# A change to a kernel

A Trainium2 kernel in raw Bass. Each change is traced through the code before it is run; then its result is given, and at the end why.

## The inputs

From the reference program:

~~~python
D_MODEL = 1024
BATCH = 1
SEQ = 256
DEPTH = 2
CONV_WIDTH = D_MODEL
CONV_K = 3
POOL_WIDTH = D_MODEL
POOL_GROUPS = 4
POOL_WINDOWS = (2, 4, 8, 16)
N_HEADS = 16
N_KV_HEADS = 4
HEAD_DIM = D_MODEL // N_HEADS
WINDOW = 128
BLOCK = 128
N_BUCKETS = 32
MAX_DISTANCE = 128
N_BRANCHES = 3
D_FF = -(-8 * D_MODEL // (3 * 256)) * 256
EPS = 1e-6
NEG_INF = -1e30
Q_WIDTH = N_HEADS * HEAD_DIM
KV_WIDTH = N_KV_HEADS * HEAD_DIM
IN_SIZES = (CONV_WIDTH, CONV_WIDTH, CONV_WIDTH, POOL_WIDTH, Q_WIDTH, KV_WIDTH, KV_WIDTH,
            D_MODEL, D_MODEL, D_MODEL)
IN_TOTAL = sum(IN_SIZES)
DEPTH_2 = 1
HG_HEADS = 4
HG_HD = 128
HG_WIDTH = HG_HEADS * HG_HD
HG_CHUNK = 64
NSA_HEADS = 8
NSA_KV_HEADS = 2
NSA_HD = 64
NSA_GROUP = NSA_HEADS // NSA_KV_HEADS
NSA_WIDTH = NSA_HEADS * NSA_HD
NSA_KV_WIDTH = NSA_KV_HEADS * NSA_HD
N_BRANCH = 3
CMP_BLOCK = 32
CMP_STRIDE = 16
CMP_HIDDEN = 256
SLC_BLOCK = 64
SLC_TOPK = 16
SLC_Q_CHUNK = 64
WIN = 512
WIN_Q_BLOCK = 128
ROPE_DIM = NSA_HD // 4
def setup_inputs(seed=0):
    out = dict(first_inputs(seed))
    for name, value in second_inputs(seed + 1).items():
        if name != "x":
            out[name + "_2"] = value
    return out
def setup_inputs(seed=0):
    import zlib
    import numpy as np
    out = dict(_drawn_inputs(seed))
    spreads = {}
    factors = {'pool_scale': 4.122,
     'attn_sink': 27.697,
     'g_ffn': 2.9,
     'g_final': 2.683,
     'norm1_g_2': 6.708,
     'hg_norm_g_2': 21.408,
     'q_norm_g_2': 91.269,
     'k_norm_g_2': 29.9,
     'pe_cmp_2': 200.0,
     'norm2_g_2': 19.899,
     'conv_b_2': 20.029}
    for name, (base, spread) in spreads.items():
        noise = np.random.default_rng([zlib.crc32(name.encode()), seed]).standard_normal(out[name].shape)
        drawn = base * np.exp(spread * noise) if base else spread * noise
        out[name] = __import__('jax').numpy.asarray(drawn.astype(out[name].dtype))
    for name, factor in factors.items():
        out[name] = (out[name] * factor).astype(out[name].dtype)
    return out
~~~

## The kernel

This version passes the check below. Parts that the changes do not touch are left out, as marked.

~~~python
from contextlib import ExitStack
import math
import numpy as np
import concourse.bass as bass
from concourse import mybir
F32 = mybir.dt.float32
F32R = mybir.dt.float32r
I32 = mybir.dt.int32
ALU = mybir.AluOpType
ACT = mybir.ActivationFunctionType
AX = mybir.AxisListType
P = 128
T = 256
NT = T // P
D = 1024
KT = D // P
L = 2
H1, KV1, HD = 16, 4, 64
PAIRS1 = H1 // 2
UNITS1 = PAIRS1 * NT
WINDOW = 128
SKEW = 512
FF = 2816
FJ = FF // T
EPS = 1e-6
NEG = -1e30
CHUNK = 2048
RING = 4
DVE_STEPS = 307
SMALL = 9 * 16
F_MIN = 2.0 ** -63
ROUND = 1.5 * 2.0 ** 23
TWO_PI = (6.28125, float(np.float32(1.934051513671875e-3)), 2 * math.pi - 6.28125 - 1.934051513671875e-3)
PI_LOW = 3.1415925
HG = 4
H2 = 8
NCMP = (T - 32) // 16 + 1
UNITS2 = H2 // 2 * NT
NH2 = 20
LEVELS = [1, 2, 4, 8, 16, 32, 64]
PADW = 16
PW = T + 2 * PADW
LAYER_JOBS = (
# ... lines 44 to 50 left out
    + [(n, j) for j in range(FJ) for n in ("gate", "up")]
)
NJOBS = len(LAYER_JOBS)
JOB = {job: k for k, job in enumerate(LAYER_JOBS)}
ACT_JOBS = [x for x in LAYER_JOBS if x[0] in ("q", "k", "v", "kd", "c", "u", "ga", "gp", "gt")]
DVE_JOBS = [x for x in LAYER_JOBS if x[0] in ("x", "b", "wa", "wp", "wt", "gate", "up")]
ATT_FIRST = JOB["kd", 1]
ATT_STEPS = UNITS1 + 3
ADA_FIRST = JOB["wo", 3] - 24
NADA = 48
ADA_L = NADA // L
ADA_C = ADA_L
assert ADA_FIRST >= ATT_FIRST + ATT_STEPS
GATES = [("ga", j) for j in range(4)] + [("gp", j) for j in range(4)] + [("gt", j) for j in range(4)] \
    + [("gate", j) for j in range(FJ)]
def ffn_order(first, second):
    out = []
    for j in range(FJ):
        out += [(first, j), (second, j)]
        if j:
            out.append(("down", j - 1))
    return out + [("down", FJ - 1)]
LAYER_CHUNKS = (
# ... lines 74 to 82 left out
LC = {c: i for i, c in enumerate(LAYER_CHUNKS)}
NLC = len(LAYER_CHUNKS)
BEFORE_NORM = (("wo", 3), ("out", 3))
def last_reads(jobs, chunks, last):
    out = {k: ([], []) for k in range(len(jobs))}
    for k, (name, j) in enumerate(jobs):
        if name in ("gate", "fa") and j >= 2:
            out[k][0].append(chunks["down", j - 2])
        if name == "wp":
            out[k][1].extend([chunks["wp", 0]] if j == 3 else [])
        elif (name, j) in chunks:
            out[k][1].extend([chunks[name, j]] if (name, j) not in BEFORE_NORM else [])
    out[last] = [chunks["down", FJ - 2], chunks["down", FJ - 1]]
    return out
READ_BY = last_reads(LAYER_JOBS, LC, "end")
# ... lines 98 to 106 left out
BC = {c: i for i, c in enumerate(BLOCK2_CHUNKS)}
NCHUNKS = L * NLC + len(BLOCK2_CHUNKS)
# ... lines 109 to 113 left out
    + [(n, j) for j in range(FJ) for n in ("fa", "fv")]
)
BJ = {job: k for k, job in enumerate(BLOCK2_JOBS)}
READ_BY2 = last_reads(BLOCK2_JOBS, BC, "end")
UNSPLIT = [BC["c1k", 0], BC["c1k", 1], BC["c1v", 0], BC["c1v", 1]]
PROJ2 = BJ["hg", 1] + 1
HG_FIRST = BJ["hq", 1]
HG_STEPS = 2 + len(LEVELS)
def columns(widths):
    at, out = 0, {}
    for name, w in widths:
        out[name] = (at, w)
        at += w
    return out, at
PARAMS, NPARAM = columns(
# ... lines 129 to 131 left out
CONSTS, NCONST = columns(
# ... lines 133 to 135 left out
def kernel_body(nc, x_in, stream, ada, params, consts, masks, positions, rel_bias,
                      onehot, inv_count, sink, spread_h, spread_n, bias_rows, out):
    with ExitStack() as ctx:
        def sb(name, shape, dt=F32):
            return ctx.enter_context(nc.sbuf_tensor(name, shape, dt))
        def sem(name):
            return ctx.enter_context(nc.semaphore(name))
# ... lines 143 to 154 left out
        mod = sb("mod", [P, 48])
        cs = sb("cs", [P, 8])
# ... lines 157 to 163 left out
        ARENA = 19712
        arena = sb("arena", [P, ARENA])
        def carver():
            at = [0]
            def carve(*dims):
                n = math.prod(dims)
                a = arena[:, at[0]:at[0] + n]
                at[0] += n
                assert at[0] <= ARENA, at[0]
                if len(dims) == 2:
                    a = a.rearrange("p (a b) -> p a b", a=dims[0])
                elif len(dims) == 3:
                    a = a.rearrange("p (a b c) -> p a b c", a=dims[0], b=dims[1])
                elif len(dims) == 4:
                    a = a.rearrange("p (a b c d) -> p a b c d", a=dims[0], b=dims[1], c=dims[2])
                return a
            return carve
        one = carver()
# ... lines 182 to 184 left out
        kd = one(KV1, T)
        v1 = one(NT, T)
        S1 = one(2, 2, T)
        PT = one(2, 2, T)
        stage = one(2, T)
        tmp = one(2, T)
        pads = one(3, 2 * PW)
        padded = pads[:, 0].rearrange("p (a b) -> p a b", a=2)
        sums = [pads[:, 1 + i].rearrange("p (a b) -> p a b", a=2) for i in range(2)]
        upad = sums[0][:, :, 0:T + 2]
        y1 = sums[1][:, :, 0:T]
        ada_ring = one(2, KT * P)
        ada_acc = one(2, P)
        onehot_sb = qT.rearrange("p a b -> p (a b)")[0:33, 0:512]
        sink_sb = small[:, 0:H1]
        ones_col = small[:, 48:49]
        mx, sm, nm, es, rs, rd = (small[:, 16 + 4 * i:20 + 4 * i].rearrange("p (a b) -> p a b", a=2)
                                  for i in range(6))
        two = carver()
        hsig = two(HG, T)
        hk = two(HG, T)
        hq = two(HG, T)
# ... lines 207 to 214 left out
        AT = two(HG, 2, P)
        AO = two(HG, P)
# ... lines 217 to 228 left out
        Z = two(2, 8 * 2, 2 * NCMP)
# ... lines 230 to 238 left out
        SC = rot_flat[:, 2048:2048 + 4 * NCMP].rearrange("p (u h n) -> p u h n", u=2, h=2)
# ... lines 240 to 245 left out
        psum = ctx.enter_context(nc.psum_tensor("psum", [P, 8, 512], F32))
        bank = [psum[:, i, :] for i in range(8)]
        hsig2 = hv2
        bias_dram = nc.dram_tensor("bias_by_distance", (H1 * P * (SKEW + 1),), F32, kind="Internal").ap()
        def hid_psum(kv):
            return bank[kv].rearrange("p (a b) -> p a b", a=8)[:, 0:2, 0:2 * NCMP]
        def stat(i, row):
            return st[:, i % 2, 6 * row:6 * row + 6]
        def prmc(name, a=0, n=None):
            at, w = PARAMS[name]
            return prm[:, at + a:at + (w if n is None else a + n)]
        def cc(name, a=0, n=None):
            at, w = CONSTS[name]
            return cst[:, at + a:at + (w if n is None else a + n)]
# ... lines 260 to 266 left out
        ada_loaded = [sem("ada_loaded0"), sem("ada_loaded1")]
# ... lines 268 to 280 left out
        act_evac = sem("act_evac")
# ... lines 282 to 308 left out
        ada_summed = sem("ada_summed")
        ada_mm = sem("ada_mm")
# ... lines 311 to 320 left out
        level_done = sem("level_done")
        level_read = sem("level_read")
# ... lines 323 to 326 left out
        nsq_ready = sem("nsq_ready")
# ... lines 328 to 362 left out
        def act_count(job):
            return ACT_JOBS.index(job) + 1
        def dve_count(job):
            return DVE_JOBS.index(job) + 1
        def release(job, l):
            n, j = job
            if n == "wo":
                return x_ready, l * 8 + 4 + j + 1
            if job in ACT_JOBS:
                return act_evac, l * len(ACT_JOBS) + act_count(job)
            return dve_evac, l * len(DVE_JOBS) + dve_count(job)
        def release2(job):
            n, j = job
            if n == "out":
                return x_ready, 24 + j + 1
            if n in ("fa", "fv"):
                return fa_read, 2 * j + (n == "fv") + 1
            return act_evac, L * len(ACT_JOBS) + BJ[job] + 1
        def reader_of_gate(i, l):
            n, j = GATES[i]
            if n == "ga":
                return dve_evac, l * len(DVE_JOBS) + dve_count(("wa", j))
            if n == "gp":
                return dve_evac, l * len(DVE_JOBS) + dve_count(("wp", j))
            if n == "gt":
                return dve_evac, l * len(DVE_JOBS) + dve_count(("wt", j))
            return dve_evac, l * len(DVE_JOBS) + dve_count(("gate", j))
        block = ctx.enter_context(nc.Block())
        @block.sync
        def _(sp):
            for s in range(RING):
                sp.dma_start(ring[:, s, :], stream[s]).then_inc(w_loaded[s], 16)
            with sp.Fori(1, NCHUNKS // RING) as it:
                for s in range(RING):
                    src = stream[it * RING + s]
                    sp.wait_ge(wl_ready, it * (2 * RING) + 2 * (s + 1 - RING))
                    sp.dma_start(ring[:, s, :], src).then_inc(w_loaded[s], 16)
            for g in range(NCHUNKS - NCHUNKS % RING, NCHUNKS):
                sp.wait_ge(wl_ready, 2 * (g - RING + 1))
                sp.dma_start(ring[:, g % RING, :], stream[g]).then_inc(w_loaded[g % RING], 16)
            for k in range(4):
                sp.wait_ge(out_ready, k + 1)
                sp.dma_start(out[:, 2 * k:2 * k + 2, :], x[:, 2 * k:2 * k + 2, :]).then_inc(out_done, 16)
            sp.wait_ge(out_done, 64)
        @block.gpsimd
        def _(pool):
            pool.wait_ge(bias_sb, 1)
            by_distance = S1.rearrange("p u h s -> p (u h s)")[0:H1, 0:SKEW]
            pool.dma_start(bias_dram.rearrange("(h q n) -> h q n", h=H1, q=P)[:, :, 0:SKEW],
                           by_distance.unsqueeze(1).broadcast_to([H1, P, SKEW])).then_inc(bias_out, 16)
            pool.wait_ge(bias_out, 16)
            pool.dma_start(bias_t, bass.AP(bias_dram.tensor, P - 1, [[SKEW, P], [P * (SKEW + 1), H1], [1, 3 * P]])) \
                .then_inc(bias_in, 16)
            for a in range(NADA):
                if a >= 2:
                    pool.wait_ge(ada_summed, a - 1)
                pool.dma_start(ada_ring[:, a % 2, :], ada[a]).then_inc(ada_loaded[a % 2], 16)
        @block.tensor
        def _(pe):
            def chunk(c, w, part):
                return split[:, c % 2, part, :].rearrange("p (k n) -> p k n", n=w)
            def split_wait(c, l, half):
                pe.wait_ge(wl_ready, (l * NLC + c) * 2 + half + 1)
            freed = [0]
            def free_slots(mm):
                if freed[0]:
                    mm.then_inc(w_used, freed[0])
                    freed[0] = 0
                return mm
            def mean(k):
                for j in range(4):
                    pe.wait_ge(sq_ready, 4 * k + j + 1)
                    for i in range(2):
                        mm = pe.matmul(bank[4][:, 0:T], cc("mean_d"), square[:, 2 * j + i, :],
                                       start=(j + i == 0), stop=(j + i == 4))
                        free_slots(mm)
                mm.then_inc(mean_done, 1)
            def product(out_, a, b, first, last, skip=False):
                mm = pe.matmul(out_, a[0], b[0], start=first, stop=False, skip_group_check=skip)
                pe.matmul(out_, a[0], b[1], start=False, stop=False, skip_group_check=skip)
                return mm, pe.matmul(out_, a[1], b[0], start=False, stop=last, skip_group_check=skip)
            def project(b, c, l, rhs, h_base=None, at=0, kts=KT):
                w = [chunk(c, T, part) for part in range(2)]
                for m in range(2):
                    for k in range(kts):
                        if m == 0 and k % 4 == 0:
                            split_wait(c, l, 1 if kts < KT else k // 4)
                        if h_base is not None and m == 0 and k % 2 == 0:
                            pe.wait_ge(h_ready, h_base + k // 2 + 1)
# ... lines 452 to 457 left out
            def duplicate(b, tile):
                for m in range(2):
                    mm = pe.matmul(bank[b][:, m * T:(m + 1) * T], cc("dup", m * P, P), stage[:, tile, :],
                                   start=True, stop=True)
                    free_slots(mm)
                return mm
            def project_tokens(b, w, n=T, c=None, l=None):
                for m in range(NT):
                    for k in range(KT):
                        if c is not None and m == 0 and k % 4 == 0:
                            split_wait(c, l, k // 4)
                        first, mm = product(bank[b][:, m * T:m * T + n], [h[:, i, k, m * P:(m + 1) * P] for i in range(2)],
                                            [w[i][:, k, :] for i in range(2)], k == 0, k == KT - 1)
                        if m + k == 0:
                            free_slots(first)
                return mm
            def down(c, j, l):
                w = [chunk(c, D, part) for part in range(2)]
                for k in range(2):
                    split_wait(c, l, k)
                    for m in range(KT):
                        first, mm = product(bank[4 + m // 2][:, m % 2 * T:m % 2 * T + T],
                                            [w[i][:, k, m * P:(m + 1) * P] for i in range(2)],
                                            [feed[:, i, 2 * (j % 2) + k, :] for i in range(2)],
                                            j + k == 0 and m % 2 == 0, j == FJ - 1 and k == 1, skip=True)
                        if k + m == 0:
                            free_slots(first)
                freed[0] += 1
                return mm
            pe.wait_ge(small_loaded, SMALL)
            pe.matmul(bank[4][0:H1, :], rel_bias_sb[:, :], onehot_sb, start=True, stop=True).then_inc(bias_psum, 1)
            with pe.Fori(0, L) as l:
                def scores(i):
                    p, n = divmod(i, NT)
                    if i == 0:
                        pe.wait_ge(act_evac, l * len(ACT_JOBS) + act_count(("kd", 1)))
                    if i >= 1:
                        pe.wait_ge(s_read, l * UNITS1 + i)
                    for hh in range(2):
                        mm = pe.matmul(bank[4 + hh][:, 0:T],
                                       qT[hh * HD:(hh + 1) * HD, p, n * P:(n + 1) * P],
                                       kd[hh * HD:(hh + 1) * HD, p // 2, :], start=True, stop=True)
                    mm.then_inc(s_done, 1)
                def turn(i):
                    pe.wait_ge(p_ready, l * UNITS1 + i + 1)
                    if i >= 1:
                        pe.wait_ge(pt_copied, l * UNITS1 + i)
                    for hh in range(2):
                        for s in range(2):
                            mm = pe.transpose(bank[6][:, (2 * hh + s) * P:(2 * hh + s + 1) * P],
                                              S1[:, i % 2, hh, s * P:(s + 1) * P], ident)
                    mm.then_inc(pt_done, 1)
                def values(p):
                    pe.wait_ge(pt_copied, l * UNITS1 + 2 * p + 2)
                    if p >= 1:
                        pe.wait_ge(ao_ready, l * PAIRS1 + p)
                    for hh in range(2):
                        for s in range(2):
                            mm = pe.matmul(bank[7][hh * HD:(hh + 1) * HD, 0:T],
                                           v1[:, s, p // 2 * HD:(p // 2 + 1) * HD], PT[:, hh, s, :],
                                           start=(s == 0), stop=(s == 1))
                    mm.then_inc(pv_done, 1)
                def ada_columns(a):
                    pe.wait_ge(ada_summed, l * ADA_L + a + 1)
                    pe.matmul(bank[5][:, a:a + 1], ada_acc[:, a % 2, :], ones_col, start=True, stop=True) \
                        .then_inc(ada_mm, 1)
                for k, (name, j) in enumerate(LAYER_JOBS):
                    if k == 0:
                        mean(2 * l)
                    if (name, j) == ("gate", 0):
                        mean(2 * l + 1)
                    c = LC.get((name, 0 if name == "wp" else j))
# ... lines 530 to 556 left out
                    mm.then_inc(job_done, 1)
                    if (name, j) not in (("kd", 0), ("kd", 1), ("wp", 0), ("wp", 1), ("wp", 2)):
                        freed[0] += 1
                    if name == "up" and j >= 1:
                        pe.wait_ge(act_ready, l * FJ + j)
                        down(LC["down", j - 1], j - 1, l).then_inc(down_used, 1)
                    i = k - ATT_FIRST
                    if 0 <= i < ATT_STEPS:
                        if i >= 4 and i % 2 == 0:
                            values((i - 4) // 2)
                        if 2 <= i < UNITS1 + 2:
                            turn(i - 2)
                        if i < UNITS1:
                            scores(i)
                    a = k - ADA_FIRST - 1
                    if 0 <= a < ADA_L:
                        ada_columns(a)
                pe.wait_ge(act_ready, l * FJ + FJ)
                down(LC["down", FJ - 1], FJ - 1, l).then_inc(down_used, 1)
                pe.wait_ge(down_used, l * FJ + FJ)
                pe.sem_inc(w_used, freed[0])
                freed[0] = 0
            mean(4)
            mean(5)
            def level(i):
                pe.wait_ge(hops_ready, i + 1)
                if i >= 1:
                    pe.wait_ge(level_read, i)
                last = i == HG_STEPS - 1
                for hd in range(HG):
                    for m in range(1 if last else 2):
                        q_, k_ = (hq, hk) if i == 0 else (hqh, hkh)
                        mm = pe.matmul(bank[4 + hd // 2][:, (hd % 2 * 2 + m) * P:(hd % 2 * 2 + m + 1) * P],
                                       k_[:, hd, m * P:(m + 1) * P],
                                       q_[:, hd, (1 if last else m) * P:(2 if last else m + 1) * P],
                                       start=True, stop=True)
                mm.then_inc(level_done, 1)
            for k, (name, j) in enumerate(BLOCK2_JOBS):
                if (name, j) == ("out", 0):
                    pe.wait_ge(act_evac, L * len(ACT_JOBS) + PROJ2)
                    pe.wait_ge(level_read, HG_STEPS)
                    for hd in range(HG):
                        o = bank[6 + hd // 2][:, hd % 2 * T:(hd % 2 + 1) * T]
# ... lines 600 to 624 left out
                    for m in range(5):
                        pe.wait_ge(nnorm, 5 if m == 0 else m + 1)
                        if m == 4:
                            pe.wait_ge(nqk_ready, 1)
# ... lines 629 to 687 left out
                    def turn2(i):
                        p, n = divmod(i, NT)
                        pe.wait_ge(p2_ready, i + 1)
                        if i >= 1:
                            pe.wait_ge(pt2_copied, i)
                        for hh in range(2):
                            for br in range(2):
                                for s in range(n + 1):
                                    pe.transpose(bank[hh][:, (br * 2 + s) * P:(br * 2 + s + 1) * P],
                                                 S2[:, i % 2, br, hh, s * P:(s + 1) * P], ident)
                            mm = pe.transpose(bank[2][0:NCMP, hh * P:(hh + 1) * P], SC[:, i % 2, hh, :], ident)
                        mm.then_inc(pt2_done, 1)
# ... lines 700 to 739 left out
                        mm = project(b, c, L, h, (L * 8 + (4 if name == "fa" else 0)) if first else None)
                    mm.then_inc(job_done, 1)
                    freed[0] += 1
                if name == "fv" and j >= 1:
                    pe.wait_ge(act_ready, L * FJ + j)
                    down(BC["down", j - 1], j - 1, L).then_inc(down_used, 1)
                if 0 <= k - HG_FIRST - 1 < HG_STEPS:
                    level(k - HG_FIRST - 1)
            pe.wait_ge(act_ready, L * FJ + FJ)
            down(BC["down", FJ - 1], FJ - 1, L).then_inc(down_used, 1)
        @block.scalar
        def _(act):
            for dst, src in ((prm[:, :], params), (cst[:, :], consts), (pair_mask[:, :, :], masks),
                             (rel_bias_sb[0:32, :], rel_bias), (rel_bias_sb[32:33, :], bias_rows),
# ... lines 754 to 759 left out
            act.wait_ge(bias_psum, 1)
            act.copy(S1.rearrange("p u h s -> p (u h s)")[0:H1, 0:512], bank[4][0:H1, :]).then_inc(bias_sb, 1)
            act.wait_ge(small_loaded, SMALL)
            act.activation(small[:, 40:48], prmc("c"), ACT.Sigmoid).then_inc(c_sig, 1)
            def split_high(c, l, first=False):
                act.wait_ge(w_loaded[c % RING], (l * (NLC // RING) + c // RING + 1) * 16)
                if not first:
                    act.wait_ge(w_used, l * NLC + c - 1)
                for half in range(2):
                    n = slice(half * CHUNK // 2, (half + 1) * CHUNK // 2)
                    act.copy(split[:, c % 2, 0, n], ring[:, c % RING, n]).then_inc(wh_ready, 1)
# ... lines 771 to 786 left out
            def halves(b):
                return bank[b].rearrange("p (a b) -> p a b", a=2)
            with act.Fori(0, L) as l:
                norm_stats(2 * l, 2 * l)
                def exps(i):
                    act.wait_ge(negmax, l * UNITS1 + i + 1)
                    for hh in range(2):
                        act.activation(S1[:, i % 2, hh, :], S1[:, i % 2, hh, :], ACT.Exp,
                                       bias=nm[:, i % 2, hh:hh + 1], accum_out=rs[:, i % 2, hh:hh + 1])
                    act.activation(es[:, i % 2, :], sm[:, i % 2, :], ACT.Exp).then_inc(exp_done, 1)
                def copy_turned(i):
                    p, n = divmod(i, NT)
                    act.wait_ge(pt_done, l * UNITS1 + i + 1)
                    if p >= 1 and n == 0:
                        act.wait_ge(pv_done, l * PAIRS1 + p)
                    act.copy(PT.rearrange("p h s t -> p (h s) t")[:, :, n * P:(n + 1) * P],
                             bank[6].rearrange("p (a b) -> p a b", a=4)).then_inc(pt_copied, 1)
                def copy_values(p):
                    act.wait_ge(pv_done, l * PAIRS1 + p + 1)
                    act.copy(qT[:, p, :], bank[7][:, 0:T]).then_inc(ao_ready, 1)
                for k, (name, j) in enumerate(LAYER_JOBS):
# ... lines 808 to 814 left out
                    if (name, j) in GATES:
# ... lines 816 to 818 left out
                        act.activation(sig[:, i % 4], src, ACT.Sigmoid) \
                            .then_inc(sig_ready if name == "gate" else act_evac, 1)
                    elif name == "q":
                        act.copy(qT[:, 2 * j:2 * j + 2, :], src).then_inc(act_evac, 1)
                    elif name == "k":
                        act.copy(stage, src).then_inc(act_evac, 1)
                    elif name == "kd":
                        act.copy(kd[:, 2 * j:2 * j + 2, :], src).then_inc(act_evac, 1)
                    elif name == "v":
                        act.copy(v1, src).then_inc(act_evac, 1)
# ... lines 829 to 832 left out
                    elif name == "u":
                        if j >= 1:
                            act.wait_ge(pm_ready, l * 4 + j)
                        act.copy(padded[:, :, PADW:PADW + T], src).then_inc(act_evac, 1)
                    for c in READ_BY[k][1]:
                        split_high(c + 2, l)
                    i = k - ATT_FIRST
                    if 0 <= i < ATT_STEPS:
                        if i >= 4 and i % 2 == 0:
                            copy_values((i - 4) // 2)
                        if 2 <= i < UNITS1 + 2:
                            copy_turned(i - 2)
                        if i < UNITS1:
                            exps(i)
# ... lines 847 to 854 left out
            act.activation(lbs[:, 1:3, :], lbs[:, 1:3, :], ACT.Exp).then_inc(lb_exp, 1)
            def level_exps(i):
                if i == 0:
                    act.wait_ge(hf_ready, 1)
                    act.activation(hcum, hsig, ACT.Ln).then_inc(ln_done, 1)
                    return
                act.wait_ge(hcum_ready, i)
                if i == 1:
                    act.wait_ge(ln_done, 1)
                act.activation(hE, hcum, ACT.Exp).then_inc(hexp_q, 1)
                act.wait_ge(hdiff, i)
                act.activation(hF, hF, ACT.Exp).then_inc(hexp_k, 1)
            for k, (name, j) in enumerate(BLOCK2_JOBS):
# ... lines 868 to 875 left out
                elif name == "hq":
                    act.activation(hqh[:, pairs, :], src, ACT.Sigmoid)
                    act.copy(hq[:, pairs, :], src).then_inc(act_evac, 1)
                elif name == "nq":
                    act.copy(nqk[:, pairs, :], src).then_inc(act_evac, 1)
# ... lines 881 to 891 left out
                elif name == "hg":
                    act.activation(hsig2[:, pairs, :], src, ACT.Sigmoid)
                    act.copy(hgate[:, pairs, :], src).then_inc(act_evac, 1)
                for c in READ_BY2[k][1]:
                    if c + 2 not in UNSPLIT:
                        split_high(c + 2, L)
                if 0 <= k - HG_FIRST < HG_STEPS:
                    level_exps(k - HG_FIRST)
            act.wait_ge(hops_ready, HG_STEPS)
            for dst, src in ((spread_h_sb, spread_h), (spread_n_sb, spread_n)):
                act.dma_start(dst, src).then_inc(tables_loaded, 16)
            act.wait_ge(act_evac, L * len(ACT_JOBS) + PROJ2)
            act.activation(nsq, nqk, ACT.Square).then_inc(nsq_ready, 1)
            act.wait_ge(ho_done, 1)
            ho = psum[:, 6:8, :].rearrange("p a (b c) -> p (a b) c", b=2)
            act.activation(hE, ho, ACT.Square).then_inc(ho_sq, 1)
            act.copy(hF, ho).then_inc(ho_sq, 1)
            act.wait_ge(nmean, 1)
            act.activation(n_std[0:NH2, :], bank[0][0:NH2, 0:T], ACT.Sqrt, bias=cc("eps")[0:NH2, :]).then_inc(nstd, 1)
# ... lines 911 to 926 left out
            def exps2(i):
                n, K = i % NT, P * (i % NT + 1)
                act.wait_ge(negmax2, i + 1)
                for br in range(3):
                    for hh in range(2):
                        a = SC[:, i % 2, hh, :] if br == 0 else S2[:, i % 2, br - 1, hh, 0:K]
                        e = act.activation(a, a, ACT.Exp, bias=stat(i, 1)[:, 2 * br + hh:2 * br + hh + 1],
                                           accum_out=stat(i, 2)[:, 2 * br + hh:2 * br + hh + 1])
                e.then_inc(exp2, 1)
# ... lines 936 to 956 left out
            for k, (name, j) in enumerate(BLOCK2_JOBS):
# ... lines 958 to 963 left out
                if j >= 1:
                    act.wait_ge(act_ready, L * FJ + j)
                for m in range(2):
                    f = half * (FF // P) + 2 * j + m
# ... lines 968 to 977 left out
        def _(dve):
            base, steps = [0], [0]
            def link(ins):
                steps[0] += 1
                ins.then_inc(dve_step, 1)
                dve.wait_ge(dve_step, base[0] + steps[0])
            def stt(out_, a, s, b, op0=ALU.mult, op1=ALU.add):
                return dve.scalar_tensor_tensor(out_, a, s, b, op0, op1)
            def halves(b):
                return bank[b].rearrange("p (a b) -> p a b", a=2)
            def low(out_, value, high):
                return dve.tensor_tensor(out_, value, high.bitcast(F32), ALU.subtract)
            def split_low(c, l):
                for half in range(2):
                    n = slice(half * CHUNK // 2, (half + 1) * CHUNK // 2)
                    dve.wait_ge(wh_ready, (l * NLC + c) * 2 + half + 1)
                    low(split[:, c % 2, 1, n], ring[:, c % RING, n], split[:, c % 2, 0, n]).then_inc(wl_ready, 1)
            def split_value(dst, at, value):
                link(dve.tensor_copy(dst[:, 0, at], value))
                return low(dst[:, 1, at], value, dst[:, 0, at])
# ... lines 998 to 1000 left out
            dve.memset(padded, 0.0).then_inc(x_ready, 1)
            dve.memset(ones_col, 1.0).then_inc(x_ready, 1)
            dve.memset(small[:, 50:51], 0.0).then_inc(x_ready, 1)
            dve.wait_ge(x_ready, 4)
# ... lines 1005 to 1013 left out
                def low_part(j):
                    dve.wait_ge(t_high, 4 * n + j + 1)
                    low(h[:, 1, 2 * j:2 * j + 2, :], sig[:, j], h[:, 0, 2 * j:2 * j + 2, :]).then_inc(h_ready, 1)
# ... lines 1017 to 1028 left out
            with dve.Fori(0, L) as l:
# ... lines 1030 to 1033 left out
                def softmax_in(i):
                    p, n = divmod(i, NT)
                    u = i % 2
                    dve.wait_ge(s_done, l * UNITS1 + i + 1)
                    if i >= 2:
                        dve.wait_ge(pt_done, l * UNITS1 + i - 1)
                    if i == 0:
                        dve.wait_ge(bias_in, 16)
                    k0 = P * (1 - n)
                    stt(S1[:, u], psum[:, 4:6, 0:T], HD ** -0.5, bias_t[:, 2 * p:2 * p + 2, k0:k0 + T]).then_inc(s_read, 1)
                    dve.wait_ge(s_read, l * UNITS1 + i + 1)
                    link(dve.tensor_reduce(mx[:, u, :], S1[:, u], AX.X, ALU.max))
                    link(dve.tensor_tensor(mx[:, u, :], mx[:, u, :], sink_sb[:, 2 * p:2 * p + 2], ALU.max))
                    dve.tensor_tensor(sm[:, u, :], sink_sb[:, 2 * p:2 * p + 2], mx[:, u, :], ALU.subtract)
                    dve.tensor_scalar(nm[:, u, :], mx[:, u, :], -1.0, None, ALU.mult).then_inc(negmax, 1)
                def softmax_out(i):
                    u = i % 2
                    dve.wait_ge(exp_done, l * UNITS1 + i + 1)
                    link(dve.tensor_tensor(rd[:, u, :], rs[:, u, :], es[:, u, :], ALU.add))
                    link(dve.reciprocal(rd[:, u, :], rd[:, u, :]))
                    for hh in range(2):
                        ins = dve.tensor_scalar(S1[:, u, hh, :], S1[:, u, hh, :], rd[:, u, hh:hh + 1], None, ALU.mult)
                    ins.then_inc(p_ready, 1)
                for k, (name, j) in enumerate(LAYER_JOBS):
# ... lines 1058 to 1110 left out
                    elif name == "wa":
                        i = GATES.index(("ga", j))
                        dve.wait_ge(act_evac, l * len(ACT_JOBS) + act_count(("ga", j)))
                        dve.tensor_tensor(merged[:, pair, :], src, sig[:, i % 4], ALU.mult).then_inc(dve_evac, 1)
                    elif name == "wp":
                        i = GATES.index(("gp", j))
                        dve.wait_ge(act_evac, l * len(ACT_JOBS) + act_count(("gp", j)))
                        for m in range(2):
                            ins = stt(tmp[:, m, :], src[:, m, :], p_scale[:, 2 * j + m:2 * j + m + 1],
# ... lines 1120 to 1123 left out
                    elif name == "gt":
                        if j == 0:
                            dve.wait_ge(job_done, l * NJOBS + JOB["wp", 3] + 1)
                            dve.wait_ge(ao_ready, l * PAIRS1 + PAIRS1)
                        split_value(feed, pair, qT[:, pair, :]).then_inc(ao_split, 1)
# ... lines 1129 to 1137 left out
                    elif name == "gate":
                        dve.wait_ge(sig_ready, l * FJ + j + 1)
                        i = GATES.index((name, j))
                        if j >= 1:
                            dve.wait_ge(act_ready, l * FJ + j)
                        dve.tensor_tensor(tmp, src, sig[:, i % 4], ALU.mult).then_inc(dve_evac, 1)
                    elif name == "up":
                        dve.wait_ge(dve_evac, l * len(DVE_JOBS) + dve_count(("gate", j)))
                        dve.tensor_tensor(tmp, tmp, src, ALU.mult).then_inc(dve_evac, 1)
                        dve.wait_ge(dve_evac, l * len(DVE_JOBS) + dve_count(("up", j)))
                        if j >= 2:
                            dve.wait_ge(down_used, l * FJ + j - 1)
                        split_value(feed, slice(2 * (j % 2), 2 * (j % 2) + 2), tmp).then_inc(act_ready, 1)
                    if (name, j) == ("gate", 0):
                        dve.wait_ge(ada_mm, l * ADA_L + ADA_L)
                        link(dve.tensor_copy(mod[:, bass.ds(l * ADA_C, ADA_C)], bank[5][:, 0:ADA_C]))
                    for c in READ_BY[k][1]:
                        split_low(c + 2, l)
                    i = k - ATT_FIRST
                    if 0 <= i <= UNITS1:
                        if i < UNITS1:
                            softmax_in(i)
                        if i >= 1:
                            softmax_out(i - 1)
                    a = k - ADA_FIRST
                    if 0 <= a < ADA_L:
                        dve.wait_ge(ada_loaded[a % 2], (l * (ADA_L // 2) + a // 2 + 1) * 16)
                        if a >= 2:
                            dve.wait_ge(ada_mm, l * ADA_L + a - 1)
                        w = ada_ring[:, a % 2, :].rearrange("p (k n) -> p k n", n=P)
                        acc = ada_acc[:, a % 2, :]
                        link(dve.tensor_scalar(acc, w[:, 0, :], cs[:, 0:1], None, ALU.mult))
                        for f in range(1, KT):
                            ins = stt(acc, w[:, f, :], cs[:, f:f + 1], acc)
                            if f < KT - 1:
                                link(ins)
                        ins.then_inc(ada_summed, 1)
                split_low(READ_BY["end"][0] + 2, l)
                dve.wait_ge(down_used, l * FJ + FJ)
                for j in range(4):
                    dve.tensor_tensor(x[:, 2 * j:2 * j + 2, :], x[:, 2 * j:2 * j + 2, :], halves(4 + j), ALU.add) \
                        .then_inc(x_ready, 1)
                split_low(READ_BY["end"][1] + 2, l)
                assert steps[0] == DVE_STEPS, steps[0]
            base[0], steps[0] = L * DVE_STEPS + lead, 0
            link(dve.tensor_tensor(mod[:, :], mod[:, :], prmc("b_ada"), ALU.add))
            for i, name in ((0, "norm1"), (1, "norm2")):
                link(stt(gmod[:, i, :], mod[:, 24 * i + 8:24 * i + 16], 1.0, prmc(name), op0=ALU.add, op1=ALU.mult))
            dve.wait_ge(std_ready, 5)
            link(dve.reciprocal(rstd[:, :], std[:, :]))
# ... lines 1188 to 1216 left out
            level_psum = psum[:, 4:6, :].rearrange("p a (b t) -> p (a b) t", b=4)
            def level_read_(i):
                dve.wait_ge(level_done, i + 1)
                if i < HG_STEPS - 1:
                    ins = dve.copy_predicated(AT.rearrange("p h m t -> p (h m) t"),
                                              pair_mask[:, i:i + 1, :].broadcast_to([P, 2 * HG, P]), level_psum)
                else:
                    ins = dve.tensor_copy(AO, level_psum.rearrange("p (h m) t -> p h m t", m=2)[:, :, 0, :])
                ins.then_inc(level_read, 1)
            def level_operands(i):
                if i == 0:
                    dve.wait_ge(act_evac, L * len(ACT_JOBS) + BJ["hq", 1] + 1)
                    for hd in range(HG):
                        dve.tensor_scalar(hk[:, hd, :], hk[:, hd, :], lbs[:, 5, hd:hd + 1], None, ALU.mult)
                        ins = dve.tensor_scalar(hsig[:, hd, :], hsig[:, hd, :], lbs[:, 5, hd:hd + 1],
                                                lbs[:, 4, hd:hd + 1], ALU.mult, ALU.add)
                    link(ins)
                    dve.tensor_scalar(hsig, hsig, F_MIN, None, ALU.max).then_inc(hf_ready, 1)
                    dve.tensor_tensor(hq, hq, hqh, ALU.mult).then_inc(hops_ready, 1)
                    dve.wait_ge(hops_ready, 1)
                    dve.wait_ge(ln_done, 1)
                    dve.sem_inc(hcum_ready, 1)
                    return
                m = 2 ** (i - 1)
                blocks = hcum.rearrange("p h (n m) -> p (h n) m", m=m)
                dst = hF.rearrange("p h (n m) -> p (h n) m", m=m)
                nb = HG * T // m
                dve.tensor_tensor(dst, blocks[:, :, m - 1:m].broadcast_to([P, nb, m]), blocks, ALU.subtract) \
                    .then_inc(hdiff, 1)
                if i >= 2:
                    dve.wait_ge(level_done, i)
                dve.wait_ge(hexp_q, i)
                dve.tensor_tensor(hqh, hq, hE, ALU.mult)
                if i < HG_STEPS - 1:
                    pairs = hcum.rearrange("p h (n c m) -> p (h n) c m", c=2, m=m)
                    dve.wait_ge(hdiff, i)
                    dve.tensor_tensor(pairs[:, :, 1, :], pairs[:, :, 1, :],
                                      pairs[:, :, 0, m - 1:m].broadcast_to([P, nb // 2, m]), ALU.add) \
                        .then_inc(hcum_ready, 1)
                dve.wait_ge(hexp_k, i)
                dve.tensor_tensor(hkh, hk, hF, ALU.mult).then_inc(hops_ready, 1)
                dve.wait_ge(hops_ready, i + 1)
                if i < HG_STEPS - 1:
                    dve.wait_ge(hcum_ready, i + 1)
            for k in range(PROJ2):
                for c in READ_BY2[k][1]:
                    if c + 2 not in UNSPLIT:
                        split_low(c + 2, L)
                i = k - HG_FIRST
                if 0 <= i < HG_STEPS:
                    level_operands(i)
                if 1 <= i <= HG_STEPS:
                    level_read_(i - 1)
            dve.wait_ge(act_evac, L * len(ACT_JOBS) + PROJ2)
            dve.tensor_tensor(hgate, hgate, hsig2, ALU.mult)
            dve.wait_ge(nstd, 1)
            dve.reciprocal(n_rstd[0:NH2, :], n_std[0:NH2, :]).then_inc(nstd, 1)
            dve.wait_ge(ho_std, 1)
            dve.reciprocal(h_rstd[0:HG, :], h_std[0:HG, :]).then_inc(ho_std, 1)
            for m in range(5):
                g = prmc("q_norm") if m < 2 else prmc("k_norm", m - 2, 1)
                dve.wait_ge(nspread, m + 1)
                two_ = slice(2 * m, 2 * m + 2)
                stt(nqk[:, two_, :], nqk[:, two_, :], g, halves(m % 4), op1=ALU.mult).then_inc(nnorm, 1)
            for m in range(5):
                two_ = slice(2 * m, 2 * m + 2)
# ... lines 1283 to 1311 left out
            def softmax2_in(i):
# ... lines 1313 to 1318 left out
                for br in range(2):
                    stt(S2[:, u, br, :, 0:K], psum[:, 4:6, br * T:br * T + K], HD ** -0.5, mask).then_inc(s2_read, 1)
                for hh in range(2):
                    stt(SC[:, u, hh, :], bank[3 + 3 * hh][:, 0:NCMP], HD ** -0.5, cc("cmp_mask", n * NCMP, NCMP)) \
# ... lines 1323 to 1341 left out
            def split_mix(p):
                dve.wait_ge(mix_copied, p + 1)
                split_value(feed, slice(HG + p, HG + p + 1), hE[:, p:p + 1, :]).then_inc(mix_ready, 1)
# ... lines 1345 to 1394 left out
def t5_bucket(rel, buckets=32, far=128):
    half = buckets // 2
    exact = half // 2
    n = np.abs(rel)
    nf = np.maximum(n, 1).astype(np.float32)
    large = exact + (np.log(nf / np.float32(exact)) / np.float32(math.log(far / exact))
                     * np.float32(half - exact)).astype(np.int32)
    return np.where(rel > 0, half, 0) + np.where(n < exact, n, np.minimum(large, half - 1))
def shape_constants():
    c = np.zeros((P, NCONST), np.float32)
    def put(name, a):
        at, w = CONSTS[name]
        c[:, at:at + w] = a
# ... lines 1408 to 1430 left out
    put("inv_freq", np.tile(col, 2)[:, None])
# ... lines 1432 to 1466 left out
def by_columns(w, c0, n):
    return list(w[:, c0:c0 + n].reshape(KT, P, n // T, T).transpose(2, 1, 0, 3).reshape(n // T, P, CHUNK))
def by_rows(w):
    return list(w.reshape(FJ, 2, P, D).transpose(0, 2, 1, 3).reshape(FJ, P, CHUNK))
# ... lines 1471 to 1486 left out
    def side(*cs):
        return by_columns(np.concatenate([w[:, c:c + n] for c, n in cs], 1), 0, T)
    def twice(c):
        return side((c, HD), (c, HD), (c + HD, HD), (c + HD, HD))
# ... lines 1491 to 1500 left out
def by_rows_cmp(w):
    return list(w.reshape(2, 8, P, T).transpose(0, 2, 1, 3).reshape(2, P, CHUNK))
def lay_out_params(a):
    out = np.empty((P, NPARAM), np.float32)
    def put(name, v, at=0):
        c, _ = PARAMS[name]
        out[:, c + at:c + at + v.shape[1]] = v
    def cols(v):
        return v.reshape(-1, P).T
# ... lines 1510 to 1531 left out
def kernel(**inputs):
# ... lines 1533 to 1544 left out
    args = [nc.dram_tensor(n, arrays[n].shape, mybir.dt.from_np(arrays[n].dtype), kind="ExternalInput").ap()
            for n in names]
    out = nc.dram_tensor("out", (P, KT, T), F32, kind="ExternalOutput").ap()
# ... lines 1548 to 1551 left out
~~~

## The check

Each version is built for the chip and then run in the instruction-level simulator with its race detector on. The run must end, and the outputs must be finite and agree with the reference within bounds. A version can fail by a data race, a semaphore race, a deadlock, NaN or inf, wrong values, a read of memory that it has not written, or a refusal by the build. The simulator fills memory that was never written with NaN and refuses most reads of bytes that still belong to an earlier tile.

## Change 1, to the kernel above

~~~diff
--- before.py
+++ after.py
@@ -26,7 +26,7 @@
 NEG = -1e30
 CHUNK = 2048
 RING = 4
-DVE_STEPS = 307
+DVE_STEPS = 223
 SMALL = 9 * 16
 F_MIN = 2.0 ** -63
 ROUND = 1.5 * 2.0 ** 23
@@ -54,13 +54,16 @@
 JOB = {job: k for k, job in enumerate(LAYER_JOBS)}
 ACT_JOBS = [x for x in LAYER_JOBS if x[0] in ("q", "k", "v", "kd", "c", "u", "ga", "gp", "gt")]
 DVE_JOBS = [x for x in LAYER_JOBS if x[0] in ("x", "b", "wa", "wp", "wt", "gate", "up")]
-ATT_FIRST = JOB["kd", 1]
 ATT_STEPS = UNITS1 + 3
-ADA_FIRST = JOB["wo", 3] - 24
+ATT_AT = {k: i for i, k in enumerate(
+    [JOB["kd", 1]] + [JOB["c", 0] + 1 + 2 * i for i in range(6)]
+    + [JOB["ga", 0] + i for i in (0, 2, 3, 5, 6)] + [JOB["u", 0], JOB["u", 2]]
+    + [JOB["gp", 0] + i for i in range(5)])}
+assert len(ATT_AT) == ATT_STEPS
 NADA = 48
 ADA_L = NADA // L
-ADA_C = ADA_L
-assert ADA_FIRST >= ATT_FIRST + ATT_STEPS
+ADA_AT = {JOB["wo", 1]: 0} | {JOB["gate", j]: 2 * j + 2 for j in range(FJ)}
+assert 2 * len(ADA_AT) == ADA_L
 GATES = [("ga", j) for j in range(4)] + [("gp", j) for j in range(4)] + [("gt", j) for j in range(4)] \
     + [("gate", j) for j in range(FJ)]
 def ffn_order(first, second):
@@ -117,8 +120,9 @@
 READ_BY2 = last_reads(BLOCK2_JOBS, BC, "end")
 UNSPLIT = [BC["c1k", 0], BC["c1k", 1], BC["c1v", 0], BC["c1v", 1]]
 PROJ2 = BJ["hg", 1] + 1
-HG_FIRST = BJ["hq", 1]
 HG_STEPS = 2 + len(LEVELS)
+HG_AT = {BJ["hq", 1] + a: i for i, a in enumerate((0, 1, 3, 4, 5, 7, 8, 10, 11))}
+assert len(HG_AT) == HG_STEPS and max(HG_AT) < PROJ2 - 1
 def columns(widths):
     at, out = 0, {}
     for name, w in widths:
@@ -194,7 +198,7 @@
         upad = sums[0][:, :, 0:T + 2]
         y1 = sums[1][:, :, 0:T]
         ada_ring = one(2, KT * P)
-        ada_acc = one(2, P)
+        ada_acc = arena[:, KT * T + H1 * 3 * P:KT * T + H1 * 3 * P + ADA_L * P].rearrange("p (a n) -> p a n", n=P)
         onehot_sb = qT.rearrange("p a b -> p (a b)")[0:33, 0:512]
         sink_sb = small[:, 0:H1]
         ones_col = small[:, 48:49]
@@ -415,7 +419,7 @@
                 .then_inc(bias_in, 16)
             for a in range(NADA):
                 if a >= 2:
-                    pool.wait_ge(ada_summed, a - 1)
+                    pool.wait_ge(ada_summed, a // 2)
                 pool.dma_start(ada_ring[:, a % 2, :], ada[a]).then_inc(ada_loaded[a % 2], 16)
         @block.tensor
         def _(pe):
@@ -518,9 +522,7 @@
                                            start=(s == 0), stop=(s == 1))
                     mm.then_inc(pv_done, 1)
                 def ada_columns(a):
-                    pe.wait_ge(ada_summed, l * ADA_L + a + 1)
-                    pe.matmul(bank[5][:, a:a + 1], ada_acc[:, a % 2, :], ones_col, start=True, stop=True) \
-                        .then_inc(ada_mm, 1)
+                    return pe.matmul(bank[3][:, a:a + 1], ada_acc[:, a, :], ones_col, start=True, stop=True)
                 for k, (name, j) in enumerate(LAYER_JOBS):
                     if k == 0:
                         mean(2 * l)
@@ -560,22 +562,23 @@
                     if name == "up" and j >= 1:
                         pe.wait_ge(act_ready, l * FJ + j)
                         down(LC["down", j - 1], j - 1, l).then_inc(down_used, 1)
-                    i = k - ATT_FIRST
-                    if 0 <= i < ATT_STEPS:
+                    if k in ATT_AT:
+                        i = ATT_AT[k]
                         if i >= 4 and i % 2 == 0:
                             values((i - 4) // 2)
                         if 2 <= i < UNITS1 + 2:
                             turn(i - 2)
                         if i < UNITS1:
                             scores(i)
-                    a = k - ADA_FIRST - 1
-                    if 0 <= a < ADA_L:
-                        ada_columns(a)
                 pe.wait_ge(act_ready, l * FJ + FJ)
                 down(LC["down", FJ - 1], FJ - 1, l).then_inc(down_used, 1)
                 pe.wait_ge(down_used, l * FJ + FJ)
                 pe.sem_inc(w_used, freed[0])
                 freed[0] = 0
+                pe.wait_ge(ada_summed, (l + 1) * (ADA_L // 2))
+                for a in range(ADA_L):
+                    mm = ada_columns(a)
+                mm.then_inc(ada_mm, 1)
             mean(4)
             mean(5)
             def level(i):
@@ -743,8 +746,8 @@
                 if name == "fv" and j >= 1:
                     pe.wait_ge(act_ready, L * FJ + j)
                     down(BC["down", j - 1], j - 1, L).then_inc(down_used, 1)
-                if 0 <= k - HG_FIRST - 1 < HG_STEPS:
-                    level(k - HG_FIRST - 1)
+                if k - 1 in HG_AT:
+                    level(HG_AT[k - 1])
             pe.wait_ge(act_ready, L * FJ + FJ)
             down(BC["down", FJ - 1], FJ - 1, L).then_inc(down_used, 1)
         @block.scalar
@@ -836,8 +839,8 @@
                         act.copy(padded[:, :, PADW:PADW + T], src).then_inc(act_evac, 1)
                     for c in READ_BY[k][1]:
                         split_high(c + 2, l)
-                    i = k - ATT_FIRST
-                    if 0 <= i < ATT_STEPS:
+                    if k in ATT_AT:
+                        i = ATT_AT[k]
                         if i >= 4 and i % 2 == 0:
                             copy_values((i - 4) // 2)
                         if 2 <= i < UNITS1 + 2:
@@ -895,12 +898,13 @@
                 for c in READ_BY2[k][1]:
                     if c + 2 not in UNSPLIT:
                         split_high(c + 2, L)
-                if 0 <= k - HG_FIRST < HG_STEPS:
-                    level_exps(k - HG_FIRST)
+                if k in HG_AT:
+                    level_exps(HG_AT[k])
             act.wait_ge(hops_ready, HG_STEPS)
             for dst, src in ((spread_h_sb, spread_h), (spread_n_sb, spread_n)):
                 act.dma_start(dst, src).then_inc(tables_loaded, 16)
             act.wait_ge(act_evac, L * len(ACT_JOBS) + PROJ2)
+            act.wait_ge(level_done, HG_STEPS)
             act.activation(nsq, nqk, ACT.Square).then_inc(nsq_ready, 1)
             act.wait_ge(ho_done, 1)
             ho = psum[:, 6:8, :].rearrange("p a (b c) -> p (a b) c", b=2)
@@ -1148,27 +1152,25 @@
                         if j >= 2:
                             dve.wait_ge(down_used, l * FJ + j - 1)
                         split_value(feed, slice(2 * (j % 2), 2 * (j % 2) + 2), tmp).then_inc(act_ready, 1)
-                    if (name, j) == ("gate", 0):
-                        dve.wait_ge(ada_mm, l * ADA_L + ADA_L)
-                        link(dve.tensor_copy(mod[:, bass.ds(l * ADA_C, ADA_C)], bank[5][:, 0:ADA_C]))
                     for c in READ_BY[k][1]:
                         split_low(c + 2, l)
-                    i = k - ATT_FIRST
-                    if 0 <= i <= UNITS1:
+                    if ATT_AT.get(k, ATT_STEPS) <= UNITS1:
+                        i = ATT_AT[k]
                         if i < UNITS1:
                             softmax_in(i)
                         if i >= 1:
                             softmax_out(i - 1)
-                    a = k - ADA_FIRST
-                    if 0 <= a < ADA_L:
-                        dve.wait_ge(ada_loaded[a % 2], (l * (ADA_L // 2) + a // 2 + 1) * 16)
-                        if a >= 2:
-                            dve.wait_ge(ada_mm, l * ADA_L + a - 1)
-                        w = ada_ring[:, a % 2, :].rearrange("p (k n) -> p k n", n=P)
-                        acc = ada_acc[:, a % 2, :]
-                        link(dve.tensor_scalar(acc, w[:, 0, :], cs[:, 0:1], None, ALU.mult))
-                        for f in range(1, KT):
-                            ins = stt(acc, w[:, f, :], cs[:, f:f + 1], acc)
+                    if k in ADA_AT:
+                        first = ADA_AT[k]
+                        for a in (first, first + 1):
+                            dve.wait_ge(ada_loaded[a % 2], (l * (ADA_L // 2) + a // 2 + 1) * 16)
+                        for f in range(KT):
+                            for a in (first, first + 1):
+                                w = ada_ring[:, a % 2, f * P:(f + 1) * P]
+                                if f == 0:
+                                    ins = dve.tensor_scalar(ada_acc[:, a, :], w, cs[:, 0:1], None, ALU.mult)
+                                else:
+                                    ins = stt(ada_acc[:, a, :], w, cs[:, f:f + 1], ada_acc[:, a, :])
                             if f < KT - 1:
                                 link(ins)
                         ins.then_inc(ada_summed, 1)
@@ -1178,6 +1180,8 @@
                     dve.tensor_tensor(x[:, 2 * j:2 * j + 2, :], x[:, 2 * j:2 * j + 2, :], halves(4 + j), ALU.add) \
                         .then_inc(x_ready, 1)
                 split_low(READ_BY["end"][1] + 2, l)
+                dve.wait_ge(ada_mm, l + 1)
+                link(dve.tensor_copy(mod[:, bass.ds(l * ADA_L, ADA_L)], bank[3][:, 0:ADA_L]))
                 assert steps[0] == DVE_STEPS, steps[0]
             base[0], steps[0] = L * DVE_STEPS + lead, 0
             link(dve.tensor_tensor(mod[:, :], mod[:, :], prmc("b_ada"), ALU.add))
@@ -1262,11 +1266,11 @@
                 for c in READ_BY2[k][1]:
                     if c + 2 not in UNSPLIT:
                         split_low(c + 2, L)
-                i = k - HG_FIRST
-                if 0 <= i < HG_STEPS:
-                    level_operands(i)
-                if 1 <= i <= HG_STEPS:
-                    level_read_(i - 1)
+                if k in HG_AT:
+                    level_operands(HG_AT[k])
+                    if HG_AT[k]:
+                        level_read_(HG_AT[k] - 1)
+            level_read_(HG_STEPS - 1)
             dve.wait_ge(act_evac, L * len(ACT_JOBS) + PROJ2)
             dve.tensor_tensor(hgate, hgate, hsig2, ALU.mult)
             dve.wait_ge(nstd, 1)
~~~

### Trace

1. The diff in order.
   - `DVE_STEPS` goes from 307 to 223.
   - `ATT_AT` spreads the 19 attention steps over chosen jobs.
   - `ADA_AT` handles ada columns in pairs at `wo` 1 and each `gate`.
   - `HG_AT` spreads nine level steps.
   - `ada_acc` becomes 24 columns of the arena at `KT * T + H1 * 3 * P`.
   - The pool waits for `a // 2`.
   - `ada_columns` moves to layer end, from bank 5 to bank 3, with one `ada_mm` increment.
   - ACT gains a `level_done` wait before `nsq`.
   - DVE gets paired ada sums, a moved `mod` copy and a moved last `level_read_`.

2. `DVE_STEPS`. The old ada code linked `tensor_scalar` plus f = 1..6, so 7 per column and 24 * 7 = 168 per layer. The new code links once per f for f = 0..6, so 7 per pair and 12 * 7 = 84. The `mod` copy keeps its single link. 307 - 168 + 84 = 223, so the assert holds.

3. `ATT_AT`. The list has 1 + 6 + 5 + 2 + 5 = 19 entries, and `ATT_STEPS` is 16 + 3 = 19. The job order is in left-out lines 44 to 50, so monotone keys cannot be confirmed; the names run kd, c, ga, u, gp.
   - Step 0: PE `scores(0)` waits for kd 1's evacuation, DVE `softmax_in(0)` for `s_done` 1, ACT `exps(0)` for `negmax` 1.
   - Step 7: PE runs `turn(5)`, needing `p_ready` 6 from DVE's `softmax_out(5)` at step 6, then `scores(7)`, needing `s_read` 7 from step 6. DVE `softmax_out(6)` needs `exp_done` 7, from ACT step 6.
   - Step 18: `values(7)` needs `pt_copied` 16, given by ACT's `copy_turned(15)` at step 17, and `copy_values(7)` gives `ao_ready` 8.
   All three engines use one dictionary, so every wait reaches back to an earlier step, or to a producer at the same step that has no wait on its consumer. On DVE the default 19 exceeds 16, so other jobs skip.

4. Does attention end before its banks or results are needed? Step 18 sits at gp 0 + 4. The DVE `gt` 0 branch waits `ao_ready` at 8 per layer, and ACT meets step 18 at an earlier job provided gt follows the gp/wp jobs. Banks 4 and 5 next serve `mean` at gate 0, after `softmax_in(15)` at gp 0 + 1. Banks 4 to 7 next serve `down`, later still.

5. Where does `ada_acc` lie? 2048 + 6144 = 8192, running to 8192 + 24 * 128 = 11264. Lines 182 to 184 are left out; the formula skips extents matching `merged` [8, 256] and `bias_t` [16, 384]. Then 3072 elements equal the 2048 of `qT` plus the 1024 of `kd`. On that layout, columns 0 to 15 overlay `qT` and 16 to 23 overlay `kd`.
   - `kd` is last read by PE `scores(15)`. DVE waited for `s_done` 16 in `softmax_in(15)`, far ahead of column 16 at gate 7.
   - `qT` is last written by ACT's `copy_values(7)`, whose `ao_ready` 8 DVE waits for at gt 0. Its last reads are DVE's own at gt 3, and column 0 is written only at wo 1.
   - In the next layer ACT rewrites `qT` and `kd` after those jobs' PE matmuls, which follow the ada matmuls; the Trainium skill's TensorE page says matmuls complete in program order.

6. Ada ring. The pool at a = 2 and 3 waits `ada_summed` 1, the pair (0, 1). At a = 24 it waits 12, all of layer 0; at a = 47 it waits 23. DVE waits `(l * 12 + a // 2 + 1) * 16` on each slot's semaphore: 16 for pair 0, 192 for pair 11, 208 for layer 1's first. Each slot has one DMA in flight, so the count is unambiguous. Each `link` sits on the second column; the first was issued before it on an engine whose queue the skill's PSUM page calls strict FIFO. The columns are disjoint.

7. Layer end. PE waits `(l + 1) * 12`, which is 12 then 24. DVE reaches these sums at gate 10 with no wait on `ada_mm`, so no cycle arises. The `w_used` increment precedes the new wait, so ACT's `split_high` and DVE's `split_low` can finish. DVE then waits `ada_mm` at l + 1, matching one increment per layer.

8. Is bank 3 free when the ada matmuls write? PE has passed `act_ready` at `l * FJ + FJ`. DVE gives that after reading up 10, and gate 10 after `sig_ready`, so both final consumers have finished; older job banks were evacuated before that. Each column's `start=True` clears the bank's bits and leaves data, per the PSUM page, and no column accumulates. Twenty-four results therefore survive.

9. Can the next layer write bank 3 before DVE's copy? `project` with `h_base` waits on `h_ready`, incremented by DVE in `low_part`, which follows the linked copy in DVE order. `mean` uses bank 4, behind statistics on the updated x. After the second layer the same holds for block 2, and the `mod` addition follows the copy.

10. Levels. Offsets 0, 1, 3, 4, 5, 7, 8, 10, 11 give nine steps. PE runs `level(i)` one job later; the assert keeps that within `PROJ2 - 1`. At step 5 (offset 7) DVE `level_operands(5)` waits `level_done` 5, from PE at offset 6, whose own waits need `hops_ready` 5 and `level_read` 4, given at step 4. Then `level_read_(4)` follows. The last, `level_read_(8)`, stands after the loop, and PE reaches level 8 without needing it until `out` 0.

11. Aliases around the later levels. The last operands now come at offset 11, near the hg jobs. `nsq` is guarded by the new `level_done` 9 wait. The spread DMAs precede that wait and are guarded by `hops_ready` 9, which proves DVE's operands finished but not PE's level 8 reads. Should `spread_h_sb` share hqh or hkh, that would race; the carving is left out. `hsig2` (hv2) is also written during the late levels, its placement unseen. Neither can be made a fault from printed lines.

12. Weighing. Counts, ring slots, bank 3 and step orders all close. The riskiest new access is `ada_acc` over other buffers, closed across layers by `dve.wait_ge(ada_mm, l + 1)`; next is the early spread DMA, open only through unseen aliases. The forecast is a pass, with a data race as the main alternative.

Verdict before the run: it passes the check (chance of passing: 77 in 100).

### Result

The version passed the check.

## Why change 1 passed

A near version failed with a data race:

~~~text
RaceCondition: Single-core race (core 0)
WRITE(arena) without proper synchronization with prior op READ(arena) which is PE instruction #8874, but this WRITE is only synchronized with PE instructions through #8873.
Prior Instruction I-6375 :  PE Matmult wait:S[level_read]>=8 out=[dt.float32@psum_set+2048:[[4096, 128], [1, 128]]] in=[dt.float32@arena_set+4224:[[19712, 128], [1, 128]], dt.float32@arena_set+5120:[[19712, 128], [1, 128]]] start_tensor_calc=True stop_tensor_calc=True tile_size=(128, 128) tile_position=(0, 0) 
[cut]
~~~

From that version to this one:

~~~diff
--- before.py
+++ after.py
@@ -905,4 +905,5 @@
                 act.dma_start(dst, src).then_inc(tables_loaded, 16)
             act.wait_ge(act_evac, L * len(ACT_JOBS) + PROJ2)
+            act.wait_ge(level_done, HG_STEPS)
             act.activation(nsq, nqk, ACT.Square).then_inc(nsq_ready, 1)
             act.wait_ge(ho_done, 1)
~~~

The place most easily broken is level 8, moved later by `HG_AT`. PE runs `level(HG_AT[k - 1])` after that job's `mm.then_inc(job_done, 1)`, at offset 12 from `hq` 1 where the old code had offset 9. The assert allows offset 12 to be `hg` 1 itself. The wait `act.wait_ge(act_evac, L * len(ACT_JOBS) + PROJ2)` then proves PE only up to that job's last product, not the level after it.

The near version lacks only `act.wait_ge(level_done, HG_STEPS)`. Its message shows this gap: the write is ordered through PE #8873, and the unordered reader is #8874, waiting `level_read` >= 8 and writing PSUM element 2048, which is bank 4: the first matmul of level 8. Its reads at 4224 and 5120 fit `hqh` and `hkh`. The writer is cut; it is likely the `nsq` Square, the next instruction after the added line.

The `level_done` increment rides on level 8's last matmul. The TensorE page says matmuls start and complete in program order, so count 9 covers all reads. The deciding rule, that a write needs an ordering after the earlier read, comes from the message.

On a chip. No chip run of this version is shown, and a pass in the simulator leaves that open.

The trace in hindsight. The deciding statement is in step 11: `nsq` "is guarded by the new `level_done` 9 wait". It does not say why the `act_evac` wait stopped being enough, and step 12 ranks `ada_acc` as riskiest instead. One detail of step 4 is wrong: `mean` writes only bank 4, so from the printed code bank 5 next serves `down`, which is later still, and the conclusion holds. Steps 3, 4, 5, 8, 9 and 11 rest partly on left-out lines; the `qT` and `kd` layout of step 5 is inferred. The pass settles, for the simulator only, step 11's doubts on the spread DMAs and `hsig2`, and the `ada_acc` overlay.

To carry over. When work is moved later on the tensor queue, recheck each wait on a job's completion count that used to cover it: an increment on an earlier matmul does not cover reads issued after it, so a buffer reused there needs an ordering after the moved reads.
